# A change to a kernel

A Trainium2 kernel in raw Bass. Each change is traced through the code before it is run; then its result is given, and at the end why.

## The inputs

From the reference program:

~~~python
D_MODEL = 1024
BATCH = 1
SEQ = 256
DEPTH = 1
CHUNK = 64
EXPAND = 2
E_A = EXPAND * D_MODEL // 2
E_B = EXPAND * D_MODEL // 2
A_GROUPS = 8
A_BLOCK = 128
B_GROUPS = 8
CONV_WIDTH = 31
PLE_DIM = 256
NORM_EPS = 1e-6
LN_EPS = 1e-5
N_IN = 3 * E_A + 3 * E_B + 2 * D_MODEL
SPLIT_IDX = [E_A, 2 * E_A, 3 * E_A, 3 * E_A + E_B, 3 * E_A + 2 * E_B,
             3 * E_A + 3 * E_B, 3 * E_A + 3 * E_B + D_MODEL]
HEAD_DIM = 64
N_HEADS_A = 8
N_HEADS_B = 8
D_A = N_HEADS_A * HEAD_DIM
D_B = N_HEADS_B * HEAD_DIM
N_IDX_HEADS = 8
IDX_DIM = 64
D_RNN = 512
N_RNN_BLOCKS = 8
RNN_BLOCK = D_RNN // N_RNN_BLOCKS
CONV_WIDTH_2 = 4
LRU_C = 8.0
D_FF = 4 * D_MODEL
MOBA_BLOCK = 256
MOBA_TOPK = 3
DSA_MAX_TOPK = 256
Q_BLOCK = 128
N_BUCKETS = 32
MAX_DISTANCE = 128
N_BRANCHES = 3
N_ATTN_HEADS = N_HEADS_A + N_HEADS_B
EPS = 1e-6
NEG = -1e30
D_IN = sum(IN_SPLITS)
IN_OFFSETS = tuple(int(o) for o in np.cumsum(IN_SPLITS)[:-1])
_drawn_inputs = setup_inputs
def setup_inputs(seed=0):
    out = dict(first_inputs(seed))
    for name, value in second_inputs(seed + 1).items():
        if name != "x":
            out[name + "_2"] = value
    return out
def setup_inputs(seed=0):
    import zlib
    import numpy as np
    out = dict(_drawn_inputs(seed))
    spreads = {}
    factors = {'b_in': 3.315,
     'a_ln_g': 3.936,
     'a_ln_b': 6.404,
     'b_conv_b': 4.24,
     'b_gn_g': 3.392,
     'b_gn_b': 6.577,
     'ple_norm_g': 9.977,
     'b_r_2': 8.0,
     'b_i_2': 7.289,
     'a_bs': 2.895}
    for name, (base, spread) in spreads.items():
        noise = np.random.default_rng([zlib.crc32(name.encode()), seed]).standard_normal(out[name].shape)
        drawn = base * np.exp(spread * noise) if base else spread * noise
        out[name] = __import__('jax').numpy.asarray(drawn.astype(out[name].dtype))
    for name, factor in factors.items():
        out[name] = (out[name] * factor).astype(out[name].dtype)
    return out
~~~

## The kernel

This version passes the check below. Parts that the changes do not touch are left out, as marked.

~~~python
import numpy as np
import concourse.bass as bass
from concourse import mybir
from contextlib import ExitStack
F32 = mybir.dt.float32
F32R = mybir.dt.float32r
ALU = mybir.AluOpType
ACT = mybir.ActivationFunctionType
P = 128
S = 256
D = 1024
KD = D // P
NR = S // P
# ... lines 14 to 16 left out
DH = 64
# ... lines 18 to 25 left out
EPS = 1e-6
LN_EPS = 1e-5
IDX_SCALE = (HEADS ** -0.5) * (DH ** -0.5)
UW = 2048
SLOTS = 3
LRU_C = 8.0
C_BIN, C_NORM, C_CONVB, C_GNG, C_GNB, C_PLE, C_FIN, C_MIX = 0, 64, 72, 80, 88, 96, 104, 112
# ... lines 33 to 47 left out
UNITS = plan_units()
# ... lines 49 to 62 left out
POOL_WORDS = 1024
# ... lines 64 to 88 left out
def block_program(nc, I, onehot, causal, scratch, out):
    ctx = ExitStack()
    with ctx:
# ... lines 92 to 95 left out
        raw = sb("raw", [P, SLOTS, UW])
        whi = sb("whi", [P, SLOTS, UW], F32R)
        wlo = sb("wlo", [P, SLOTS, UW], F32R)
        a_parts = sb("a_parts", [P, 2, KD, S], F32R)
        a_hi, a_lo = a_parts[:, 0, :, :], a_parts[:, 1, :, :]
        b_hi, b_lo = sb("b_hi", [P, KD, S], F32R), sb("b_lo", [P, KD, S], F32R)
        c_hi, c_lo = sb("c_hi", [P, NT, S], F32R), sb("c_lo", [P, NT, S], F32R)
        x_res = sb("x_res", [P, NR, D])
        g_bc = sb("g_bc", [P, D])
        abc = sb("abc", [P, 3 * UW])
        x_rows = abc[:, 0:UW].rearrange("p (r n) -> p r n", r=NR)
        v_rows = x_rows
        mix = abc[:, 0:UW].rearrange("p (t s) -> p t s", t=KD)
        gate_a = mix
        xr = abc[:, UW:2 * UW].rearrange("p (r n) -> p r n", r=NR)
        u_act = abc[:, UW:2 * UW].rearrange("p (t s) -> p t s", t=KD)
        gate_b = u_act
        conv = abc[:, 2 * UW:3 * UW].rearrange("p (t s) -> p t s", t=KD)
        x_g = x_rows
        squared = abc[:, UW:3 * UW].rearrange("p (x q n) -> p x q n", x=2, q=4)
        gates2 = abc[:, :].rearrange("p (r n) -> p r n", r=NR)
        xcc = abc[:, 0:1024].rearrange("p (t s) -> p t s", t=NT)
        lru_r = abc[:, 1024:2048].rearrange("p (t s) -> p t s", t=NT)
        lru_i = abc[:, 2048:3072].rearrange("p (t s) -> p t s", t=NT)
# ... lines 120 to 127 stand in the diff
        ki = reg_d[:, 1024:1280]
        score = reg_d[:, 1280:1664]
        keep = reg_d[:, 1664:2048]
        z = [reg_d[:, 0:384], reg_d[:, 384:768]]
        reg_e = sb("reg_e", [P, UW])
# ... lines 133 to 140 left out
        x4_rows = reg_e[:, :].rearrange("p (r n) -> p r n", r=NR)
        reg_f = sb("reg_f", [P, UW])
        bias_v = reg_f[0:1, 0:1024]
        bias_rows = b_hi[:, 0:4, :].rearrange("p t s -> p (t s)")
# ... lines 145 to 151 left out
        reg_w = sb("reg_w", [P, UW])
# ... lines 153 to 157 left out
        fin_bc = reg_w[:, 0:1024]
# ... lines 159 to 190 left out
        ssq = sb("ssq", [P, NR])
        rinv = sb("rinv", [P, NR])
        rstd = sb("rstd", [P, NR])
        table_probe = sb("table_probe", [1, 1])
        bn = sb("bn", [P, NR, 4, 6])
        mv = sb("mv", [P, NR, 2])
        gs = r3_bc[0:NT, :]
        gr = c_hi[:, 2, :]
# ... lines 199 to 205 stand in the diff
        M = [ctx.enter_context(nc.psum_tensor(f"misc{i}", [P, 512], F32)) for i in range(4)] + [sums[:, 3, :]]
        merged_T = [M[3], M[0], M[1], M[2]]
        out_bank = [[U[2], U[0]], [U[1], M[4]]]
        wo_bank = [[U[WO[0] % SLOTS], U[WO[1] % SLOTS]], [U[WO[2] % SLOTS], M[4]]]
# ... lines 210 to 215 stand in the diff
            late_loaded consts hi_ready lo_ready multiplied act_drained dve_drained vchain achain
            ssq_ready rinv_ready rstd_ready xr_ready first_loaded first_hi first_lo in_hi
            in_lo xr_T xT_loaded pT_hi pT_lo wsT_sb rowsum_mm bs_ready
            h_ready tap conv_mean d_ready gsq_ready gvar_ready gstd_ready grcp_ready gbc_ready
            hn_ready silu_ready yb_ready stats_v vvar_ready vstd_ready vn_ready mixed y_a ya_hi
            ya_lo yb_hi yb_lo mg_hi mg_lo x1_hi x1_lo gate_sig
            b2_hi b2_lo rb_ready rcol_ready gfree dots
            relu_done sc_step bias_rows_T rv_ready heads_ready y_mm pool_lo_ready scratch_stored
# ... lines 224 to 230 stand in the diff
        loaded = [sems["loaded0"], sems["loaded1"], sems["loaded2"]]
        bias_loaded = [sems["bias_loaded0"], sems["bias_loaded1"]]
        bias_reloaded = [sems["bias_reloaded0"], sems["bias_reloaded1"]]
        Sm = sems
        block = ctx.enter_context(nc.Block())
        def unit_bank(c):
            return M[1] if c == FIRST["xc"] else U[c % SLOTS]
        def unit_words(c):
            kind = UNITS[c][0]
            return {"ple": 1024, "ple2": 1024}.get(kind, UW)
# ... lines 241 to 273 left out
        def slot3(ring, slot, k):
            return ring[:, slot, :].rearrange("p (k n) -> p k n", k=k)
# ... lines 276 to 287 left out
        def _(sy):
            for r in range(NR):
                sy.dma_start(x_rows[:, r, :], I["x"][0].rearrange("(r p) d -> r p d", p=P)[r]
                             ).then_inc(Sm[f"x_loaded{r}"], 16)
            def load(c):
                if c >= SLOTS:
                    sy.wait_ge(Sm["lo_ready"], lo_count(c - SLOTS))
                    if shared(c - SLOTS):
                        sy.wait_ge(Sm["pool_lo_ready"], pool_count(c - SLOTS))
                kind, j = UNITS[c]
                k = {"ple": 2, "ple2": 2, "pa2": 4, "pb2": 4, "pc2": 4}.get(kind, KD // 2 if kind in ROW_PAIRS + ROW_HALVES else KD)
                if kind == "ki":
                    dst = slot3(raw, c % SLOTS, KD)
                    sy.dma_start(dst[:, :, 0:DH + HEADS], w2[:, :, off2["ki"]:off2["ki"] + DH + HEADS]
# ... lines 302 to 304 left out
                if c == 0:
                    sy.dma_start(dst[:, 0:KD // 2, :], src[:, 0:KD // 2, :]).then_inc(Sm["first_loaded"], 16)
                    dst, src = dst[:, KD // 2:, :], src[:, KD // 2:, :]
                sy.dma_start(dst, src).then_inc(loaded[c % SLOTS], 16)
            for c in range(LOOP0):
                load(c)
                if c == 2:
                    sy.dma_start(vectors[:, 120:], I["vectors"][:, 120:]).then_inc(Sm["vec2_loaded"], 16)
                    sy.dma_start(wsT, I["ws_T"]).then_inc(Sm["early_loaded"], 16)
                    sy.dma_start(bs_bc, I["a_bs"][0].partition_broadcast(P)).then_inc(Sm["early_loaded"], 16)
                    sy.dma_start(bias_v, I["b_in"][:, 1024:2048]).then_inc(Sm["early_loaded"], 16)
                    sy.dma_start(pT_raw, I["p_T"]).then_inc(Sm["early_loaded"], 16)
                if c == 6:
                    sy.dma_start(x_res[:, :, :], I["x"][0].rearrange("(r p) d -> p r d", p=P)
                                 ).then_inc(Sm["xT_loaded"], 16)
                    sy.dma_start(g_bc[:, :], I["final_g"].partition_broadcast(P)).then_inc(Sm["xT_loaded"], 16)
                if c == FIRST["pb"] + 1:
                    sy.wait_ge(Sm["yb_ready"], 4)
                    sy.dma_start(causal_sb, causal).then_inc(Sm["late_loaded"], 16)
                    sy.dma_start(onehot_sb, onehot).then_inc(Sm["late_loaded"], 16)
                    sy.dma_start(relb_sb, I["rel_bias_2"]).then_inc(Sm["late_loaded"], 16)
                    sy.wait_ge(Sm["gfree"], 1)
                    for w, name in enumerate(("w_r_2", "w_i_2")):
                        for half in range(2):
                            sy.dma_start(w_gates[64 * half:64 * half + 64, w, :, 64 * half:64 * half + 64],
                                         I[name][0].rearrange("(t h) c d -> h c t d", h=2)[half]
                                         ).then_inc(Sm["late_loaded"], 16)
                if c == FIRST["wo"]:
                    sy.wait_ge(Sm["pv_mm"], 2 * HEADS)
                    sy.dma_start(fin_bc, I["final_norm_g_2"].partition_broadcast(P)).then_inc(Sm["late_loaded"], 16)
                if c == GATE[3]:
                    sy.wait_ge(Sm["scratch_stored"], 16)
                    load_bias(sy, 0)
                    load_bias(sy, 1)
            with sy.Fori(0, LOOP_PAIRS // PAIRS_A_TURN) as i:
                for q in range(PAIRS_A_TURN):
                    for half in range(2):
                        c = LOOP0 + 2 * q + half
                        sy.wait_ge(Sm["lo_ready"], 6 * i + lo_count(c - SLOTS))
                        if half == 0:
                            src = w_up[:, :, bass.ds(S * PAIRS_A_TURN * i + S * (q + 1), S)]
                            dst = slot3(raw, c % SLOTS, KD)
                        else:
                            src = w_down[:, bass.ds(PAIRS_A_TURN * i + q, 1), :, :].rearrange("p a k n -> p (a k) n")
                            dst = slot3(raw, c % SLOTS, 2)
                        sy.dma_start(dst, src).then_inc(loaded[c % SLOTS], 16)
# ... lines 351 to 361 stand in the diff
                gp.memset(t[:, :], val).then_inc(Sm["consts"], 1)
            gp.memset(sel_var[:, :, :], 0.0).then_inc(Sm["consts"], 1)
            gp.wait_ge(Sm["consts"], 4)
            gp.affine_select(out=ident[:, :], in_=ident[:, :], compare_op=ALU.not_equal, fill=1.0, base=0,
                             pattern=[[-1, P]], channel_multiplier=1).then_inc(Sm["consts"], 1)
# ... lines 367 to 377 left out
            for c in range(FIRST["out"]):
# ... lines 379 to 381 left out
                if shared(c):
                    gp.wait_ge(Sm["hi_ready"], c + 1)
                    for w0 in (0, POOL_WORDS) if pool_alone(c) else (POOL_WORDS,):
                        cols = slice(w0, w0 + POOL_WORDS)
                        gp.tensor_tensor(wlo[:, c % SLOTS, cols], raw[:, c % SLOTS, cols],
                                         whi[:, c % SLOTS, cols].bitcast(F32), ALU.subtract
# ... lines 388 to 404 left out
            for h in range(HEADS):
# ... lines 406 to 409 left out
                gp.tensor_tensor(bkm[h % 2][:, 0:S], bt, keep[:, 0:S], ALU.add).then_inc(Sm["bkm_ready"], 1)
                gp.tensor_tensor(bkm[h % 2][:, S:S + P], bt[:, P:S], keep[:, S:S + P], ALU.add
# ... lines 412 to 420 left out
        def _(act):
            chain = [0]
            def link(ins):
                chain[0] += 1
                ins.then_inc(Sm["achain"], 1)
                act.wait_ge(Sm["achain"], chain[0])
            act.dma_start(vec, I["vectors"][:, 0:120]).then_inc(Sm["vec_loaded"], 16)
            act.wait_ge(Sm["consts"], 6)
            act.activation(table_probe[:, :], ones[0:1, 0:1], ACT.Sqrt)
            def hi(c):
# ... lines 431 to 433 left out
                act.activation(ring_view(whi, c), ring_view(raw, c), ACT.Copy).then_inc(Sm["hi_ready"], 1)
# ... lines 435 to 438 left out
            act.activation(abc[:, 2 * UW + D:2 * UW + D + 512], x_rows[:, 1, 0:512], ACT.Square,
                           accum_out=fin_sq[:, 0:1]).then_inc(Sm["ssq_ready"], 1)
            act.wait_ge(Sm["rinv_ready"], 1)
            act.activation(rstd[:, :], rinv[:, :], ACT.Sqrt).then_inc(Sm["rstd_ready"], 1)
            act.wait_ge(Sm["first_loaded"], 16)
            act.activation(whi[:, 0, 0:UW // 2], raw[:, 0, 0:UW // 2], ACT.Copy).then_inc(Sm["first_hi"], 1)
            act.wait_ge(loaded[0], 16)
            act.activation(whi[:, 0, UW // 2:], raw[:, 0, UW // 2:], ACT.Copy).then_inc(Sm["hi_ready"], 1)
            act.wait_ge(Sm["vec_loaded"], 16)
            for k in range(KD):
# ... lines 449 to 452 left out
                act.activation(a_hi[:, k, :], M[k % 4][:, S * (k // 4):S * (k // 4) + S], ACT.Copy,
                               scale=vec[:, C_NORM + k:C_NORM + k + 1]).then_inc(Sm["in_hi"], 1)
                if k == 3:
                    hi(1)
            def drain_tiles(c, dst, func, col):
                act.wait_ge(Sm["multiplied"], c + 1)
                for n in range(2):
                    ins = act.activation(dst(n), U[c % SLOTS][:, S * n:S * n + S], func,
                                         bias=vec[:, col + n:col + n + 1])
# ... lines 462 to 473 left out
            def gn_square(b):
                act.wait_ge(Sm["d_ready"], 2 * (b + 1))
                act.activation(gn_sq, conv[:, 4 * b:4 * b + 4, :], ACT.Square).then_inc(Sm["gsq_ready"], 1)
            def gn_std(b):
                act.wait_ge(Sm["gvar_ready"], b + 1)
                act.activation(gs, M[2][0:NT, 0:S], ACT.Sqrt, bias=LN_EPS).then_inc(Sm["gstd_ready"], 1)
            def gn_silu(b):
                act.wait_ge(Sm["hn_ready"], 2 * (b + 1))
                for t in range(4 * b, 4 * b + 4):
                    act.activation(conv[:, t, :], conv[:, t, :], ACT.Silu, bias=vec[:, C_GNB + t:C_GNB + t + 1],
                                   scale=vec[:, C_GNG + t:C_GNG + t + 1]).then_inc(Sm["silu_ready"], 1)
            for c in range(1, FIRST["pa"] + 1):
# ... lines 486 to 513 left out
                if c == 4:
                    act.wait_ge(Sm["early_loaded"], 64)
                    act.activation(c_hi[:, 0:2, :], pT_raw, ACT.Copy).then_inc(Sm["pT_hi"], 1)
                    act.wait_ge(Sm["bv_zero"], 1)
                    act.activation(bias_hi, bias_v, ACT.Copy).then_inc(Sm["bv_hi"], 1)
                if c == FIRST["u"] + 1:
                    act.wait_ge(Sm["vvar_ready"], 1)
                    act.activation(rstd[:, :], rinv[:, :], ACT.Sqrt).then_inc(Sm["vstd_ready"], 1)
# ... lines 522 to 544 left out
            for j in range(4):
                hi(FIRST["pb"] + 2 + j)
                act.wait_ge(Sm["mg_added"], j + 1)
# ... lines 548 to 551 left out
            act.activation(sp[:, 1, :], sp[:, 0, :], ACT.Exp, scale=-1.0).then_inc(Sm["lam_exp"], 1)
            def squares(src, stat, at, done):
                p, r = at
                act.activation(squared[:, stat // 2, 2 * p + r, :], src[:, r, 512 * p:512 * p + 512], ACT.Square,
                               accum_out=square_sums[:, stat, p, r:r + 1]).then_inc(Sm[done], 1)
# ... lines 557 to 590 left out
            act.activation(r1_col[:, :], r1_sum[:, :], ACT.Sqrt).then_inc(Sm["r1_ready"], 1)
# ... lines 592 to 618 left out
            act.activation(r23_col[:, :, :], r23_sum[:, :, :], ACT.Sqrt).then_inc(Sm["r23_ready"], 1)
# ... lines 620 to 624 left out
            def exps(h):
                act.wait_ge(Sm["z_ready"], h + 1)
                for r, cols in ((1, slice(0, S)), (0, slice(S, S + P))):
                    act.activation(z[h % 2][:, cols], z[h % 2][:, cols], ACT.Exp, bias=nmx[:, h, r:r + 1],
                                   accum_out=rs[:, h, r:r + 1]).then_inc(Sm["exp_done"], 1)
            def copy_pT(h):
# ... lines 631 to 633 left out
                act.activation(pT[h % 2], M[2 + h % 2][:, 0:384], ACT.Copy).then_inc(Sm["pT_copied"], 1)
            def round_o(t):
                act.wait_ge(Sm["pv_mm"], 2 * (t + 1))
                act.activation(a_hi[:, t, :], M[4][:, S * (t % 2):S * (t % 2) + S], ACT.Copy
                               ).then_inc(Sm["o_hi"], 1)
            for c in range(FIRST["qi"] + 1, FIRST["pc2"] + 1):
# ... lines 640 to 643 left out
                if now == "g2" and n % 2:
# ... lines 645 to 648 left out
                    for r in range(NR):
                        act.activation(gates2[:, r, S * (n - 1):S * (n + 1)], U[(c - 1 + r) % SLOTS][:, :], ACT.Tanh,
                                       scale=rh_col[:, r:r + 1]).then_inc(Sm["act_drained"], 1)
# ... lines 652 to 658 left out
                if c == LRU_AT + 1:
                    for t in range(NT):
                        act.wait_ge(Sm["ri_ready"], t + 1)
                        act.activation(lru_r[:, t, :], M[t][:, 0:S], ACT.Sigmoid, bias=vec2[:, D_BR + t:D_BR + t + 1])
                        act.activation(lru_i[:, t, :], M[t][:, S:2 * S], ACT.Sigmoid,
                                       bias=vec2[:, D_BI + t:D_BI + t + 1]).then_inc(Sm["ri_act"], 1)
                if c == LRU_AT + 2:
                    for t in range(NT):
                        col = sp[:, 7, t:t + 1]
# ... lines 668 to 670 left out
                        act.activation(lru_a[:, t, :], lru_r[:, t, :], ACT.Exp, scale=col)
                        act.activation(lru_b[:, t, :], lru_r[:, t, :], ACT.Tanh, scale=col
                                       ).then_inc(Sm["lru_act"], 1)
                if c == LRU_AT + 5:
                    act.wait_ge(Sm["lru_dve"], 1)
                    act.activation(lru_b, lru_b, ACT.Sqrt, scale=-1.0).then_inc(Sm["lru_act"], 1)
                if c == SCAN_AT + 4:
                    act.wait_ge(Sm["lru_dve"], 4)
                    act.activation(c_hi[:, :, :], lru_a, ACT.Copy).then_inc(Sm["yc_hi"], 1)
# ... lines 680 to 689 left out
            for j in range(6):
                hi(FIRST["pc2"] + 3 + j)
                if j >= 4:
                    for n in (2 * (j - 4), 2 * (j - 4) + 1):
                        act.wait_ge(Sm["m2_T"], n + 1)
                        act.activation(b_hi[:, 2 * n:2 * n + 2, :], merged_T[n][:, :].rearrange("p (t s) -> p t s", t=2),
                                       ACT.Copy, scale=0.5).then_inc(Sm["m2_hi"], 1)
            mlp_gain = vec2[:, D_MLP:D_MLP + KD]
            for j in range(3):
                hi(WO[j] + 3)
            rounded(0, x4_T_bank, a_hi, mlp_gain, "x4_T", "x4_lo", "x4_hi")
            hi(WO[3] + 3)
# ... lines 702 to 708 stand in the diff
            act.activation(tmp[:, 0, :], U[UP0 % SLOTS][:, :], ACT.Relu).then_inc(Sm["act_drained"], 1)
            act.wait_ge(Sm["sq_up"], 1)
            act.activation(b_hi[:, 0:2, :], tmp[:, 1, :].rearrange("p (t s) -> p t s", t=2), ACT.Copy
                           ).then_inc(Sm["h_hi"], 1)
            def hi_at(slot, count_loaded, count_mult):
                act.wait_ge(loaded[slot], count_loaded)
                act.wait_ge(Sm["multiplied"], count_mult)
                act.activation(whi[:, slot, :], raw[:, slot, :], ACT.Copy).then_inc(Sm["hi_ready"], 1)
            def loop_body(i, last=False):
                for q in range(PAIRS_A_TURN):
                    for half in range(2):
                        c = LOOP0 + 2 * q + half
                        n = c + 2
                        if not (last and n > LOOP0 + 6):
                            hi_at(n % SLOTS, 32 * i + 16 * (n // SLOTS + 1), 6 * i + (n - SLOTS + 1))
                        if half == 1:
                            act.wait_ge(Sm["multiplied"], 6 * i + c)
                            act.wait_ge(Sm["h_lo"], 3 * i + q + 1)
                            act.activation(tmp[:, 0, :].rearrange("p (t s) -> p t s", t=2), sums[:, 2:4, S:2 * S],
                                           ACT.Copy).then_inc(Sm["act_drained"], 1)
                            act.wait_ge(Sm["sq_up"], 3 * i + q + 2)
                            b = 2 * ((q + 1) % 3)
                            act.activation(b_hi[:, b:b + 2, :], tmp[:, 1, :].rearrange("p (t s) -> p t s", t=2),
                                           ACT.Copy).then_inc(Sm["h_hi"], 1)
            with act.Fori(0, LOOP_PAIRS // PAIRS_A_TURN - 1) as i:
# ... lines 734 to 754 stand in the diff
            def link(ins):
                chain[0] += 1
                ins.then_inc(Sm["vchain"], 1)
                ve.wait_ge(Sm["vchain"], chain[0])
            def col(t, n):
                return t[:, n:n + 1]
            def lo(c):
# ... lines 762 to 764 left out
                dst, src, part = ring_view(wlo, c), ring_view(raw, c), ring_view(whi, c)
                if shared(c):
                    dst, src, part = (ap[:, 0:UW - POOL_WORDS] for ap in (dst, src, part))
                ve.tensor_tensor(dst, src, part.bitcast(F32), ALU.subtract).then_inc(Sm["lo_ready"], 1)
            def split_lo(dst, src, part, done):
                ve.tensor_tensor(dst, src, part.bitcast(F32), ALU.subtract).then_inc(Sm[done], 1)
# ... lines 771 to 773 left out
            link(ve.tensor_tensor_reduce(out=abc[:, 2 * UW + D + 512:3 * UW], in0=x_rows[:, 1, 512:D],
                                         in1=x_rows[:, 1, 512:D], scale=1.0, scalar=0.0, op0=ALU.mult, op1=ALU.add,
                                         accum_out=ssq[:, 1:2]))
            ve.wait_ge(Sm["ssq_ready"], 2)
            link(ve.tensor_tensor(ssq[:, 1:2], ssq[:, 1:2], fin_sq[:, 0:1], ALU.add))
            link(ve.tensor_scalar(rinv[:, :], ssq[:, :], 1.0 / D, EPS, ALU.mult, ALU.add))
            ve.reciprocal(rinv[:, :], rinv[:, :]).then_inc(Sm["rinv_ready"], 1)
            ve.wait_ge(Sm["rstd_ready"], 1)
            for r in range(NR):
                ve.tensor_scalar(xr[:, r, :], x_rows[:, r, :], rstd[:, r:r + 1], None, ALU.mult
                                 ).then_inc(Sm["xr_ready"], 1)
            def first_lo(half, done):
                cols = slice(UW // 2 * half, UW // 2 * half + UW // 2)
                ve.tensor_tensor(wlo[:, 0, cols], raw[:, 0, cols], whi[:, 0, cols].bitcast(F32), ALU.subtract
# ... lines 788 to 801 left out
            link(ve.tensor_tensor(fm[:, :], vec[:, C_FIN:C_FIN + KD], vec[:, C_MIX:C_MIX + KD], ALU.mult))
            taps = [0]
            def conv_taps(n):
                for _ in range(n):
# ... lines 806 to 814 left out
                    if k == 0:
                        ve.wait_ge(Sm["h_ready"], pair + 2)
                        ve.tensor_scalar(dst, h_pad[:, t, 0:S], col(w_conv, t), col(vec, C_CONVB + t),
                                         ALU.mult, ALU.add).then_inc(Sm["tap"], 1)
                    else:
                        ve.scalar_tensor_tensor(dst, h_pad[:, t, k:k + S], col(w_conv, k * KD + t), acc,
                                                ALU.mult, ALU.add).then_inc(Sm["tap"], 1)
# ... lines 822 to 848 left out
            for c in range(1, FIRST["pa"] + 1):
# ... lines 850 to 871 left out
                if kind == "v" and j == 3:
# ... lines 873 to 876 left out
                    ve.reciprocal(rinv[:, :], rinv[:, :]).then_inc(Sm["vvar_ready"], 1)
# ... lines 878 to 936 left out
            for j in range(4):
# ... lines 938 to 940 left out
                if j == 3:
                    ve.wait_ge(Sm["mg_added"], 1)
# ... lines 943 to 945 left out
                ve.tensor_tensor(tiles, tiles, two(tmp[:, j % 3, :]), ALU.add).then_inc(Sm["mg_added"], 1)
# ... lines 947 to 953 left out
            ve.scalar_tensor_tensor(sp[:, 0, :], lam, -1.0, lam, ALU.mult, ALU.max).then_inc(Sm["lam_abs"], 1)
# ... lines 955 to 966 left out
            def log_last():
# ... lines 968 to 970 left out
                ve.tensor_scalar(sp[:, 7, :], sp[:, 6, :], -LRU_C, None, ALU.mult).then_inc(Sm["lam_ready"], 1)
            def rows_added(dst, src, bank, at, half, whole, done):
                p, r = at
                if r == 0:
                    ve.wait_ge(Sm[half], p + 1)
                else:
                    ve.wait_ge(Sm["multiplied"], whole + 1)
                cols = slice(512 * p, 512 * p + 512)
                ve.tensor_tensor(dst[:, r, cols], src[:, r, cols], bank[:, :], ALU.add).then_inc(Sm[done], 1)
# ... lines 980 to 987 left out
            def x2_sum(p, r):
# ... lines 989 to 992 left out
                cols = slice(512 * p, 512 * p + 512)
                ve.tensor_tensor(x_res[:, r, cols], x_res[:, r, cols], tmp[:, n % 3, :], ALU.add
                                 ).then_inc(Sm["x2_rows"], 1)
            def xg_product(p, r):
                cols = slice(512 * p, 512 * p + 512)
# ... lines 998 to 1021 left out
            ve.reciprocal(r1_sum[:, :], r1_sum[:, :]).then_inc(Sm["r1_inv"], 1)
# ... lines 1023 to 1048 left out
            ve.reciprocal(r23_sum[:, :, :], r23_sum[:, :, :]).then_inc(Sm["r23_inv"], 1)
# ... lines 1050 to 1060 left out
            def score_step(h):
                ve.wait_ge(Sm["relu_done"], h + 1)
                for r, cols in ((1, slice(0, S)), (0, slice(S, S + P))):
# ... lines 1064 to 1067 left out
                    else:
                        ve.wait_ge(Sm["sc_step"], 2 * h - (r == 1))
                        ve.scalar_tensor_tensor(score[:, cols], relu_t[h % 2][:, cols], wi[:, r, h:h + 1],
                                                score[:, cols], ALU.mult, ALU.add).then_inc(Sm["sc_step"], 1)
            topk = [0]
            def top_rounds(n):
                for _ in range(n):
# ... lines 1075 to 1077 left out
                    for r, v in views:
                        ve.wait_ge(Sm["km_step"], 4 * i - (r == 1)) if i else ve.wait_ge(Sm["sc_step"], 18)
                        ve.max(top8[:, r, :], v).then_inc(Sm["km_step"], 1)
                    for r, v in views:
                        ve.wait_ge(Sm["km_step"], 4 * i + 2 - (r == 1))
                        ve.match_replace(v, top8[:, r, :], v, TAKEN).then_inc(Sm["km_step"], 1)
# ... lines 1084 to 1110 left out
            for c in range(FIRST["qi"] + 1, FIRST["pc2"] + 1):
# ... lines 1112 to 1123 left out
                elif kind == "ki":
# ... lines 1125 to 1128 left out
                    ve.tensor_copy(wiT, U[d % SLOTS][0:DH + HEADS, 0:S]).then_inc(Sm["dve_drained"], 1)
# ... lines 1130 to 1154 left out
                if c == IDX_AT + 4:
                    for r, cols in ((1, slice(0, S)), (0, slice(S, S + P))):
                        ve.wait_ge(Sm["sc_step"], 16)
                        ve.wait_ge(Sm["late_loaded"], 16 * 7)
                        ve.scalar_tensor_tensor(score[:, cols], score[:, cols], IDX_SCALE, causal_sb[:, cols],
                                                ALU.mult, ALU.add).then_inc(Sm["sc_step"], 1)
                if kind == "xc" and j == 1:
                    ve.wait_ge(Sm["xcc_ready"], 1)
                    ve.wait_ge(Sm["dve_drained"], drained_count(d))
                    for k in range(TAPS2):
                        for t in range(NT):
# ... lines 1166 to 1169 left out
                            else:
                                ve.wait_ge(Sm["xcc_ready"], NT * (k - 1) + t + 2)
                                ve.scalar_tensor_tensor(xcc[:, t, :], xc[:, t, k:k + S],
                                                        col(vec2, D_CW2 + NT * k + t), xcc[:, t, :], ALU.mult,
                                                        ALU.add).then_inc(Sm["xcc_ready"], 1)
                if TOP_AT <= c < TOP_AT + 4:
                    top_rounds(KEEP // 8 // 4)
                if c == TOP_AT + 4:
                    ve.wait_ge(Sm["km_step"], 4 * (KEEP // 8))
# ... lines 1179 to 1219 left out
            for n in range(6):
# ... lines 1221 to 1223 left out
                cols = slice(2 * S * j, 2 * S * j + 2 * S)
                for half in range(2):
# ... lines 1226 to 1232 left out
                    ins = ve.scalar_tensor_tensor(dst, by, 1.0, src[:, :], ALU.add, ALU.mult)
                    if half == 0:
# ... lines 1235 to 1238 left out
                if kind != "pc2":
                    for half in range(2):
                        if half == 0:
# ... lines 1242 to 1244 left out
                        ins = ve.tensor_tensor(merged_rows[:, half, cols], merged_rows[:, half, cols], tmp[:, half, :],
                                               ALU.add)
                        if kind == "pb2":
                            link(ins)
                        else:
                            ins.then_inc(Sm["mg_added"], 1)
# ... lines 1251 to 1257 left out
            def x4_sum(p, r):
                rows_added(x4_rows, x_res, wo_bank[p][r], (p, r), "wo_half", WO[2 + p], "x4_ready")
# ... lines 1260 to 1272 left out
            link(ve.tensor_scalar(rinv[:, :], ssq[:, :], 1.0 / D, EPS, ALU.mult, ALU.add))
            ve.reciprocal(rr[:, 0, :], rinv[:, :]).then_inc(Sm["r4_ready"], 1)
            act0 = drained_count(UP0)
            def square_lo(count, slot):
                ve.wait_ge(Sm["h_hi"], count)
                split_lo(b_lo[:, 2 * slot:2 * slot + 2, :], two(tmp[:, 1, :]), b_hi[:, 2 * slot:2 * slot + 2, :],
# ... lines 1279 to 1282 left out
            def relu_squares(drained, summed, count, slot):
                ve.wait_ge(Sm["act_drained"], drained)
                ve.tensor_tensor(two(tmp[:, 0, :]), sums[:, 2:4, 0:S], two(tmp[:, 0, :]), ALU.add
# ... lines 1286 to 1289 left out
                square_lo(count, slot)
            def loop_body(i, last=False):
                for q in range(PAIRS_A_TURN):
                    for half in range(2):
                        c = LOOP0 + 2 * q + half
                        if half == 1:
                            relu_squares(3 * i + (act0 + q + 1), 3 * i + (q + 1), 3 * i + (q + 2), (q + 1) % 3)
                        n = c + 2
                        if not (last and n > LOOP0 + 6):
                            ve.wait_ge(Sm["hi_ready"], 6 * i + (n + 1))
                            ve.tensor_tensor(wlo[:, n % SLOTS, :], raw[:, n % SLOTS, :],
                                             whi[:, n % SLOTS, :].bitcast(F32), ALU.subtract
                                             ).then_inc(Sm["lo_ready"], 1)
            with ve.Fori(0, LOOP_PAIRS // PAIRS_A_TURN - 1) as i:
                loop_body(i)
# ... lines 1305 to 1327 stand in the diff
                return pe.transpose(dst, src[:, r, P * k:P * k + P], ident[:, :])
            def begin(c):
                pe.wait_ge(Sm["lo_ready"], lo_count(c))
                if shared(c):
                    pe.wait_ge(Sm["pool_lo_ready"], pool_count(c))
# ... lines 1333 to 1347 left out
            def product(dst, stationary, moving, kt, first=True, last=True):
                for k in range(kt):
                    (sh, sl), (mh, ml) = stationary(k), moving(k)
                    pe.matmul(dst, sh, mh, start=first and k == 0, stop=False)
                    pe.matmul(dst, sh, ml, start=False, stop=False)
                    ins = pe.matmul(dst, sl, mh, start=False, stop=last and k == kt - 1)
                return ins
            def weights(slot, kt, n0, n1):
                h, l = slot3w(whi, slot, kt), slot3w(wlo, slot, kt)
                return lambda k: (h[:, k, n0:n1], l[:, k, n0:n1])
            def slot3w(ring, slot, kt):
                words = UW if kt != 2 else 1024
                return ring[:, slot, 0:words].rearrange("p (k n) -> p k n", k=kt)
# ... lines 1361 to 1364 left out
            def columns(c, h, l, kt=KD, t0=0, between=None):
                begin(c)
                for n in range(2):
                    if n == 1 and between is not None:
                        between()
                    ins = product(unit_bank(c)[:, S * n:S * n + S], weights(c % SLOTS, kt, P * n, P * n + P),
                                  tiles(h, l, t0), kt)
                ins.then_inc(Sm["multiplied"], 1)
            def arriving(units, h, l, arrive, early=6, between=None, after=-1, at=None, begin=begin):
                def tile_products(c, k):
                    hs, ls = slot3w(whi, c % SLOTS, KD), slot3w(wlo, c % SLOTS, KD)
                    for n in range(2):
                        dst, cols = U[c % SLOTS][:, S * n:S * n + S], slice(P * n, P * n + P)
                        pe.matmul(dst, hs[:, k, cols], h[:, k, :], start=k == 0 and n == 0, stop=False,
                                  skip_group_check=True)
                        pe.matmul(dst, ls[:, k, cols], h[:, k, :], start=False, stop=False, skip_group_check=True)
                        arrive(k, 1)
                        ins = pe.matmul(dst, hs[:, k, cols], l[:, k, :], start=False, stop=k == KD - 1,
                                        skip_group_check=True)
# ... lines 1384 to 1396 left out
            def arrival(hi_done, lo_done, tiles_each=1, before=0):
                def arrive(k, part):
                    pe.wait_ge(Sm[lo_done if part else hi_done], before + k // tiles_each + 1)
                return arrive
            def rows_out(c, h, l, bias=None):
                half = UNITS[c][1] % 2
# ... lines 1403 to 1423 left out
            def first_arrive(k, part):
# ... lines 1425 to 1428 left out
                pe.wait_ge(Sm["in_lo" if part else "in_hi"], k + 1)
# ... lines 1430 to 1591 left out
            def values(t):
                v, head = (vb, 2 * t) if t < PAIRS // 2 else (va, 2 * t - HEADS)
                cols = [slice(DH * (head + n), DH * (head + n) + DH) for n in range(2)]
# ... lines 1595 to 1612 left out
            for c in range(FIRST["ki"], FIRST["pc2"]):
# ... lines 1614 to 1620 left out
                else:
                    columns(c, b_hi, b_lo, between=norm_broadcast if c == FIRST["xc"] else None)
# ... lines 1623 to 1644 left out
            def merged_rows_T(j):
                pe.wait_ge(Sm["mg_added"], 4 + 2 * j + 2)
# ... lines 1647 to 1652 left out
            def branch(c, h, l, t0, between=None):
# ... lines 1654 to 1656 left out
                for r, bank in enumerate((U[c % SLOTS], M[c % SLOTS])):
                    ins = product(bank[:, :], row_tiles(h, l, r, t0), weights(c % SLOTS, 4, 0, 2 * S), 4)
# ... lines 1659 to 1673 left out
            def x4_turned(p):
                pe.wait_ge(Sm["x4_ready"], 2 * p + 2)
                turned(x4_rows, p, x4_T_bank, "x4_T")
            pe.wait_ge(Sm["m2_lo"], 2)
            pe.wait_ge(Sm["dve_drained"], drained_count(FIRST["pa2"]))
            rows_half(WO[0], wo_bank[0], b_hi, b_lo)
            merged_rows_T(1)
            pe.wait_ge(Sm["dve_drained"], drained_count(FIRST["pa2"] + 1))
            rows_half(WO[1], wo_bank[1], b_hi, b_lo)
            pe.wait_ge(Sm["m2_lo"], 4)
            rows_half(WO[2], wo_bank[0], b_hi, b_lo, "wo_half")
            rows_half(WO[3], wo_bank[1], b_hi, b_lo, "wo_half", between=lambda: x4_turned(0))
            def up_block(slot):
                for n in range(2):
                    bank, wt = sums[:, 2 + n, :], weights(slot, KD, P * n, P * n + P)
                    for k in range(KD):
                        wh, wl = wt(k)
                        pe.matmul(bank.rearrange("p (b s) -> p b s", b=2), wh, a_parts[:, :, k, :], start=k == 0,
                                  stop=False, skip_group_check=True)
# ... lines 1693 to 1698 stand in the diff
                r, half = divmod(n, 2)
                rows, cols = slice(P * r, P * r + P), slice(512 * half, 512 * half + 512)
                for k in range(2):
                    hh, hl = b_hi[:, h0 + k, rows], b_lo[:, h0 + k, rows]
                    pe.matmul(M[n][:, :], hh, wh[:, k, cols], start=first and k == 0, stop=False,
                              skip_group_check=True)
                    pe.matmul(M[n][:, :], hl, wh[:, k, cols], start=False, stop=False, skip_group_check=True)
                    ins = pe.matmul(M[n][:, :], hh, wl[:, k, cols], start=False, stop=last and k == 1,
                                    skip_group_check=True)
                if last:
                    ins.then_inc(Sm["y_mm"], 1)
                return ins
            def down_block(slot, h0, first):
                for n in range(2 * NR):
                    ins = down_quarter(slot, h0, n, first=first)
                ins.then_inc(Sm["multiplied"], 1)
            def last_two_downs(slot, last_slot, h0, last_h0):
                for n in (0, 1, 2):
                    down_quarter(slot, h0, n)
                pe.wait_ge(Sm["lo_ready"], lo_count(len(UNITS) - 1))
# ... lines 1719 to 1727 stand in the diff
                    c = LOOP0 + 2 * q
                    pe.wait_ge(Sm["lo_ready"], 6 * i + lo_count(c))
                    if not (first and q == 0):
                        pe.wait_ge(Sm["up_summed"], 3 * i + q)
                    up_block(c % SLOTS)
                    pe.wait_ge(Sm["lo_ready"], 6 * i + lo_count(c + 1))
                    pe.wait_ge(Sm["h_lo"], 3 * i + (q + 1))
                    if last and q == PAIRS_A_TURN - 1:
                        last_two_downs((c + 1) % SLOTS, (len(UNITS) - 1) % SLOTS, 2 * q, 2 * (LOOP_PAIRS % 3))
                    else:
                        down_block((c + 1) % SLOTS, 2 * q, first and q == 0)
            pairs(0, first=True)
            with pe.Fori(1, LOOP_PAIRS // PAIRS_A_TURN - 1) as i:
                pairs(i)
            pairs(LOOP_PAIRS // PAIRS_A_TURN - 1, last=True)
# ... lines 1743 to 1760 left out
def kernel(**inputs):
# ... lines 1762 to 1773 left out
    out = nc.dram_tensor("out", [1, S, D], F32, kind="ExternalOutput").ap()
# ... lines 1775 to 1777 left out
~~~

## The check

Each version is built for the chip and then run in the instruction-level simulator with its race detector on. The run must end, and the outputs must be finite and agree with the reference within bounds. A version can fail by a data race, a semaphore race, a deadlock, NaN or inf, wrong values, a read of memory that it has not written, or a refusal by the build. The simulator fills memory that was never written with NaN and refuses most reads of bytes that still belong to an earlier tile.

## Change 1, to the kernel above

~~~diff
--- before.py
+++ after.py
@@ -120,8 +120,8 @@
         lru_a = abc[:, 3072:4096].rearrange("p (t s) -> p t s", t=NT)
         lru_b = abc[:, 4096:5120].rearrange("p (t s) -> p t s", t=NT)
         y_rows = abc[:, 0:UW].rearrange("p (r n) -> p r n", r=NR)
-        y_sq = abc[:, UW:UW + D]
-        y_g = abc[:, 2 * UW:2 * UW + D].rearrange("p (r n) -> p r n", r=NR)
+        y_sq = abc[:, UW:2 * UW].rearrange("p (r n) -> p r n", r=NR)
+        y_g = abc[:, 2 * UW:3 * UW].rearrange("p (r n) -> p r n", r=NR)
         reg_d = sb("reg_d", [P, KD * (S + PAD)])
         h_pad = reg_d[:, :].rearrange("p (t s) -> p t s", t=KD)
         qi = reg_d[:, 0:1024].rearrange("p (t s) -> p t s", t=NT)
@@ -199,7 +199,8 @@
         sel_bc = c_lo[:, 2:4, :].rearrange("p a (t m) -> p (a t) m", m=P)
         wiT = r8_bc[0:DH + HEADS, :]
         sp = sb("sp", [P, 8, NT])
-        fin_sq = sp[:, 0, :]
+        fin_sq = sp[:, 0:2, :].rearrange("p a b -> p (a b)")
+        fin_bias = sp[:, 2, :]
         mx, nmx, rs, rr = (r3_bc[:, 32 * n:32 * n + 32].rearrange("p (h r) -> p h r", r=NR) for n in range(4))
         sums = ctx.enter_context(nc.psum_tensor("sums", [P, 4, 512], F32))
         U = [sums[:, i, :] for i in range(SLOTS)]
@@ -210,6 +211,8 @@
         x1_T_bank = [M[2], M[3], M[2], M[3]]
         x2_T_bank = [M[0], M[1], M[2], M[3]]
         x4_T_bank = [M[3], M[0], M[1], M[2]]
+        fin_parts = [(0, 0, 512), (0, 512, D), (1, 0, 512), (1, 512, 768), (1, 768, D)]
+        own_gain, by_vector = 256, 640
         def turned_tile(banks, k):
             return banks[2 * (k // 4) + k % 2][:, S * (k // 2 % 2):S * (k // 2 % 2) + S]
         names = """loaded0 loaded1 loaded2 wiT_ready wi_T wi_ready x_loaded0 x_loaded1 vec_loaded vec2_loaded early_loaded
@@ -224,7 +227,7 @@
             bias_loaded0 bias_loaded1 xcc_ready ri_ready ri_act lru_act lru_dve yc_act
             km_ready bkm_ready s_mm z_ready exp_done p_ready t_mm pT_copied pv_mm o_hi o_lo yc_hi
             yc_lo m2_hi m2_lo x4_hi x4_lo r4_ssq r4_ready sq_up h_hi h_lo fin_y
-            fin_ssq fin_inv fin_std fin_out fin_act fin_g stored bias_reloaded0 bias_reloaded1 mg_added km_step
+            fin_ssq fin_inv fin_std fin_out fin_act fin_g fin_bias fin_part most_mm stored bias_reloaded0 bias_reloaded1 mg_added km_step
             mx_ready up_summed x3_ready u_gated sel_ready branch_half m2_T out_half x1_rows x1_T x1_sq r1_inv r1_ready gate_half ple_scaled x2_rows x2_T x2_sq xg_rows xg_sq
             r23_inv r23_ready diag_ready rbc_T wo_half x4_T x4_ready bv_zero bv_hi bv_lo mix_ready lam_abs lam_exp lam_ready""".split()
         sems = {n: sem(n) for n in names}
@@ -351,11 +354,12 @@
             c = LOOP0 + 2 * LOOP_PAIRS
             sy.wait_ge(Sm["lo_ready"], lo_count(c - SLOTS))
             sy.dma_start(slot3(raw, c % SLOTS, 2), w_down[:, FF // S - 1, :, :]).then_inc(loaded[c % SLOTS], 16)
-            for r in range(NR):
-                sy.wait_ge(Sm["fin_out"], r + 1)
-                sy.dma_start(out[0].rearrange("(r p) d -> r p d", p=P)[r][:, 0:512], y_rows[:, r, 0:512]
-                             ).then_inc(Sm["stored"], 16)
-            sy.wait_ge(Sm["stored"], 16 * 2 * NR)
+            out_rows = out[0].rearrange("(r p) d -> r p d", p=P)
+            sy.wait_ge(Sm["fin_act"], 1)
+            sy.dma_start(out_rows[0], y_rows[:, 0, :]).then_inc(Sm["stored"], 16)
+            sy.wait_ge(Sm["fin_out"], 2)
+            sy.dma_start(out_rows[1][:, 0:by_vector], y_rows[:, 1, 0:by_vector]).then_inc(Sm["stored"], 16)
+            sy.wait_ge(Sm["stored"], 16 * 3)
         @block.gpsimd
         def _(gp):
             for t, val in ((ident, 0.0), (ones, 1.0), (o128, 1.0 / P)):
@@ -702,7 +706,7 @@
             rounded(1, x4_T_bank, a_hi, mlp_gain, "x4_T", "x4_lo", "x4_hi")
             act.wait_ge(Sm["x4_ready"], 4)
             for r in range(NR):
-                act.activation(y_sq, x4_rows[:, r, :], ACT.Square, accum_out=ssq[:, r:r + 1]
+                act.activation(y_sq[:, 0, :], x4_rows[:, r, :], ACT.Square, accum_out=ssq[:, r:r + 1]
                                ).then_inc(Sm["r4_ssq"], 1)
                 act.wait_ge(Sm["r4_ssq"], r + 1)
             act.wait_ge(Sm["multiplied"], UP0 + 1)
@@ -734,21 +738,33 @@
                 loop_body(i)
             loop_body(LOOP_PAIRS // PAIRS_A_TURN - 1, last=True)
             act.activation(table_probe[:, :], ones[0:1, 0:1], ACT.Sqrt)
-            for r in range(NR):
-                for half in range(2):
-                    n = 2 * r + half
-                    act.wait_ge(Sm["fin_y"], n + 1)
-                    act.activation(y_sq[:, 512 * half:512 * half + 512], y_rows[:, r, 512 * half:512 * half + 512],
-                                   ACT.Square, accum_out=fin_sq[:, n:n + 1]).then_inc(Sm["fin_ssq"], 1)
-                act.wait_ge(Sm["fin_inv"], r + 1)
-                act.activation(rstd[:, r:r + 1], rinv[:, r:r + 1], ACT.Sqrt).then_inc(Sm["fin_std"], 1)
-                act.wait_ge(Sm["fin_std"], r + 1)
-                act.wait_ge(Sm["fin_g"], r + 1)
-                act.activation(y_rows[:, r, 512:1024], y_g[:, r, :], ACT.Copy, scale=rstd[:, r:r + 1]
-                               ).then_inc(Sm["fin_act"], 1)
-                act.wait_ge(Sm["fin_act"], r + 1)
-                act.dma_start(out[0].rearrange("(r p) d -> r p d", p=P)[r][:, 512:1024], y_rows[:, r, 512:1024]
-                              ).then_inc(Sm["stored"], 16)
+            def fin_square(n):
+                r, c0, c1 = fin_parts[n]
+                act.wait_ge(Sm["fin_y"], n + 1)
+                act.activation(y_sq[:, r, c0:c1], y_rows[:, r, c0:c1], ACT.Square, accum_out=fin_sq[:, n:n + 1]
+                               ).then_inc(Sm["fin_ssq"], 1)
+            def fin_root(r, last, biases):
+                act.wait_ge(Sm["fin_ssq"], last + 1)
+                act.wait_ge(Sm["fin_bias"], biases)
+                act.activation(rstd[:, r:r + 1], fin_sq[:, last:last + 1], ACT.Sqrt, scale=1.0 / D,
+                               bias=fin_bias[:, r:r + 1]).then_inc(Sm["fin_std"], 1)
+            fin_square(0)
+            fin_square(1)
+            fin_root(0, 1, 1)
+            act.wait_ge(Sm["fin_inv"], 1)
+            act.wait_ge(Sm["fin_g"], 2)
+            act.activation(y_rows[:, 0, :], y_g[:, 0, :], ACT.Copy, scale=rinv[:, 0:1]).then_inc(Sm["fin_act"], 1)
+            fin_square(2)
+            fin_square(3)
+            fin_square(4)
+            fin_root(1, 4, 3)
+            act.wait_ge(Sm["fin_inv"], 2)
+            act.wait_ge(Sm["fin_g"], 3)
+            act.activation(y_rows[:, 1, by_vector:], y_g[:, 1, by_vector:], ACT.Copy, scale=rinv[:, 1:2]
+                           ).then_inc(Sm["fin_act"], 1)
+            act.wait_ge(Sm["fin_act"], 2)
+            act.dma_start(out[0].rearrange("(r p) d -> r p d", p=P)[1][:, by_vector:], y_rows[:, 1, by_vector:]
+                          ).then_inc(Sm["stored"], 16)
         @block.vector
         def _(ve):
             chain = [0]
@@ -1305,23 +1321,52 @@
             loop_body(LOOP_PAIRS // PAIRS_A_TURN - 1, last=True)
             ve.wait_ge(Sm["r4_ready"], 1)
             ve.wait_ge(Sm["late_loaded"], 16 * 8)
-            for r in range(NR):
-                for half in range(2):
-                    n, cols = 2 * r + half, slice(512 * half, 512 * half + 512)
-                    ve.wait_ge(Sm["y_mm"], n + 1)
-                    ve.scalar_tensor_tensor(y_rows[:, r, cols], M[n][:, :], rr[:, 0, r:r + 1],
-                                            x4_rows[:, r, cols], ALU.mult, ALU.add).then_inc(Sm["fin_y"], 1)
-                ve.wait_ge(Sm["fin_y"], 2 * r + 2)
-                ve.tensor_tensor(y_g[:, r, :], y_rows[:, r, 512:1024], fin_bc[:, 512:1024], ALU.mult
+            def fin_sum(n):
+                r, c0, c1 = fin_parts[n]
+                q = 2 * r + c0 // 512
+                if n == 3:
+                    ve.wait_ge(Sm["fin_part"], 1)
+                ve.wait_ge(Sm["y_mm"], n + 1)
+                bank, rest = (M[q], x4_rows) if n < 3 else (U[n - 3], y_rows)
+                ve.scalar_tensor_tensor(y_rows[:, r, c0:c1], bank[:, 0:c1 - c0], rr[:, 0, r:r + 1],
+                                        rest[:, r, c0:c1], ALU.mult, ALU.add).then_inc(Sm["fin_y"], 1)
+            def fin_gain(r, c0, c1, sums):
+                ve.wait_ge(Sm["fin_y"], sums)
+                ve.tensor_tensor(y_g[:, r, c0:c1], y_rows[:, r, c0:c1], fin_bc[:, c0:c1], ALU.mult
                                  ).then_inc(Sm["fin_g"], 1)
-                ve.wait_ge(Sm["fin_ssq"], 2 * r + 2)
-                link(ve.tensor_tensor(ssq[:, r:r + 1], fin_sq[:, 2 * r:2 * r + 1], fin_sq[:, 2 * r + 1:2 * r + 2],
-                                      ALU.add))
-                link(ve.tensor_scalar(rinv[:, r:r + 1], ssq[:, r:r + 1], 1.0 / D, EPS, ALU.mult, ALU.add))
-                ve.reciprocal(rinv[:, r:r + 1], rinv[:, r:r + 1]).then_inc(Sm["fin_inv"], 1)
+            def fin_recip(r):
                 ve.wait_ge(Sm["fin_std"], r + 1)
-                ve.scalar_tensor_tensor(y_rows[:, r, 0:512], y_rows[:, r, 0:512], rstd[:, r:r + 1],
-                                        fin_bc[:, 0:512], ALU.mult, ALU.mult).then_inc(Sm["fin_out"], 1)
+                ve.reciprocal(rinv[:, r:r + 1], rstd[:, r:r + 1]).then_inc(Sm["fin_inv"], 1)
+            fin_sum(0)
+            fin_gain(0, 0, 512, 1)
+            fin_sum(1)
+            ve.wait_ge(Sm["fin_ssq"], 1)
+            ve.tensor_scalar(fin_bias[:, 0:1], fin_sq[:, 0:1], 1.0 / D, EPS, ALU.mult, ALU.add
+                             ).then_inc(Sm["fin_bias"], 1)
+            fin_gain(0, 512, D, 2)
+            fin_recip(0)
+            ve.wait_ge(Sm["most_mm"], 1)
+            ve.scalar_tensor_tensor(y_rows[:, 1, 512:D], M[3][:, :], rr[:, 0, 1:2], x4_rows[:, 1, 512:D], ALU.mult,
+                                    ALU.add).then_inc(Sm["fin_part"], 1)
+            fin_sum(2)
+            fin_sum(3)
+            fin_sum(4)
+            ve.wait_ge(Sm["fin_ssq"], 3)
+            ve.tensor_scalar(fin_bias[:, 2:3], fin_sq[:, 2:3], 1.0 / D, EPS, ALU.mult, ALU.add
+                             ).then_inc(Sm["fin_bias"], 1)
+            fin_gain(1, 512, D, 5)
+            ve.wait_ge(Sm["fin_bias"], 2)
+            ve.wait_ge(Sm["fin_ssq"], 4)
+            ve.scalar_tensor_tensor(fin_bias[:, 1:2], fin_sq[:, 3:4], 1.0 / D, fin_bias[:, 2:3], ALU.mult, ALU.add
+                                    ).then_inc(Sm["fin_bias"], 1)
+            fin_gain(1, own_gain, 512, 5)
+            fin_recip(1)
+            ve.wait_ge(Sm["fin_inv"], 2)
+            ve.scalar_tensor_tensor(y_rows[:, 1, 0:own_gain], y_rows[:, 1, 0:own_gain], rinv[:, 1:2],
+                                    fin_bc[:, 0:own_gain], ALU.mult, ALU.mult).then_inc(Sm["fin_out"], 1)
+            ve.wait_ge(Sm["fin_g"], 4)
+            ve.tensor_scalar(y_rows[:, 1, own_gain:by_vector], y_g[:, 1, own_gain:by_vector], rinv[:, 1:2], None,
+                             ALU.mult).then_inc(Sm["fin_out"], 1)
         @block.tensor
         def _(pe):
             def rows_T(src, k, r, dst):
@@ -1693,6 +1738,14 @@
                         ins = pe.matmul(bank[:, 0:S], wl, a_hi[:, k, :], start=False, stop=k == KD - 1,
                                         skip_group_check=True)
                 ins.then_inc(Sm["multiplied"], 1)
+            def last_part(slot, h0, n):
+                wh = whi[:, slot, :].rearrange("p (k n) -> p k n", k=2)
+                wl = wlo[:, slot, :].rearrange("p (k n) -> p k n", k=2)
+                r, c0, c1 = fin_parts[n]
+                bank, rows = U[n - 3][:, 0:c1 - c0], slice(P * r, P * r + P)
+                ins = product(bank, lambda k: (b_hi[:, h0 + k, rows], b_lo[:, h0 + k, rows]),
+                              lambda k: (wh[:, k, c0:c1], wl[:, k, c0:c1]), 2)
+                ins.then_inc(Sm["y_mm"], 1)
             def down_quarter(slot, h0, n, first=False, last=False):
                 wh = whi[:, slot, :].rearrange("p (k n) -> p k n", k=2)
                 wl = wlo[:, slot, :].rearrange("p (k n) -> p k n", k=2)
@@ -1719,9 +1772,10 @@
                 pe.wait_ge(Sm["h_lo"], LOOP_PAIRS + 1)
                 for n in (0, 1):
                     down_quarter(last_slot, last_h0, n, last=True)
-                down_quarter(slot, h0, 3)
-                for n in (2, 3):
-                    down_quarter(last_slot, last_h0, n, last=True)
+                down_quarter(slot, h0, 3).then_inc(Sm["most_mm"], 1)
+                down_quarter(last_slot, last_h0, 2, last=True)
+                for n in (3, 4):
+                    last_part(last_slot, last_h0, n)
             arriving([UP0], a_hi, a_lo, arrival("x4_hi", "x4_lo"), early=4, between=lambda: x4_turned(1), at=2)
             def pairs(i, first=False, last=False):
                 for q in range(PAIRS_A_TURN):
~~~

### Trace

1. Hunks in order.
   - `y_sq`, `y_g`: views of `abc` grow to words 2048:4096 and 4096:6144, two rows each.
   - `fin_sq` becomes eight words of `sp` rows 0 and 1; `fin_bias` is `sp` row 2.
   - `fin_parts` has five parts; `own_gain, by_vector = 256, 640`.
   - Semaphores `fin_bias`, `fin_part`, `most_mm` are added.
   - Sync queue: two output stores, final wait `16 * 3`.
   - Scalar: the x4 squares use `y_sq[:, 0, :]`; the final block becomes `fin_square`/`fin_root`.
   - Vector: final block rewritten.
   - Tensor: `last_part` into U[0] and U[1]; new order in `last_two_downs`.

2. Views. `abc` is `3 * UW` = 6144 words, so `y_g` ends exactly at its end. `y_rows` takes 0:2048, `y_sq` 2048:4096, `y_g` 4096:6144: disjoint. The newly covered words 3072:4096 and 5120:6144 carried `lru_a` and `gates2` earlier. Could an old access still be running? The first final write follows `y_mm`, whose matmuls wait on `h_lo` at `LOOP_PAIRS + 1`. That stands behind the MLP input, the x4 rows and all the branch gating. The chain orders them.

3. `sp` is [P, 8, NT] with NT = 4, as `[:, 1024:2048]` split by 256 columns gives. The merge of rows 0 and 1 is contiguous, eight columns; indices 0 to 4 are used. The startup uses of `fin_sq[:, 0:1]` keep their address. The later lam uses of `sp` rows 0, 1 and up end with the recurrent branch. `fin_bias` columns 0, 1, 2 fit in four.

4. PSUM banks. `sums` has four banks and M[0..3] are four more: eight. `last_part` writes `U[n - 3][:, 0:256]`, banks `sums[0]` and `sums[1]`. In the loop, `up_block` writes only `sums[:, 2 + n, :]`, and the readers take `sums[:, 2:4, ...]`. Could U[0] or U[1] still be read as the UP0 bank? That ReLU read precedes the first `sq_up` and `h_hi`, hence `h_lo`, before the first down product. It is closed.

5. Tensor order by hand. `slot` quarters 0, 1, 2 run; after the two waits, the last unit's quarters 0 and 1 give `y_mm` 1 and 2. Then `down_quarter(slot, h0, 3)` gives `most_mm` 1: `last` is false, so its returned instruction has no other increment. The last unit's quarter 2 gives `y_mm` 3, and `last_part` 3 and 4 give 4 and 5. M[3] holds every unit but the last, and nothing writes it after `most_mm`. The increment rides on the matmul, and the Trainium skill's TensorE page says matmuls complete in program order.

6. Is reading M[3] without a `stop=True` a fault? The Trainium skill's PSUM page says `last_mm` has no observable effect and allows a synchronised read of a partial sum. These matmuls carry `skip_group_check=True`. The read is legal as far as that page goes.

7. `last_part` arithmetic. `product` starts the bank at k = 0 and stops at k = 1, two k tiles, with `b_hi[:, h0 + k, rows]` and row slice 128:256. Columns 512:768 and 768:1024 index `wh`, which is viewed as two by 1024. Each output is 256 fp32 wide, inside one bank. `lo_ready` for the last unit and `h_lo` were waited on earlier on the same queue. Each of U[0] and U[1] holds one group, so one group's start clears no other group's bits.

8. Vector sums. n = 0, 1, 2 give q = 0, 1, 2, matching M[0], M[1], M[2] with `x4_rows`. The partial stores M[3]·rr + x4 into row 1, 512:1024, after `most_mm`. n = 3 waits `fin_part` 1 and `y_mm` 4, then adds U[0]·rr to `y_rows` in place; n = 4 does 768:1024 with U[1], after the same wait on the same queue. The sum is x4 + rr·(M[3] + last unit), the full value. Each instruction has one PSUM tensor input; `rr` is an SBUF pointer scalar. Meanwhile the matmuls write other banks, so no collision appears.

9. Row 0 handshake. `fin_y` 1 → square 0 → `fin_ssq` 1 → bias 0 = sq0/D + EPS → `fin_bias` 1. `fin_y` 2 → square 1 → `fin_ssq` 2. `fin_root(0, 1, 1)` waits for both and takes the root of sq1/D + bias 0: correct. `fin_std` 1 → reciprocal → `fin_inv` 1. The Copy also waits `fin_g` 2, covering both halves of `y_g` row 0. Its write over `y_rows` row 0 follows both squares, through `fin_ssq` 2, and both gain reads. The Sync queue stores after `fin_act` 1.

10. Row 1 handshake. Squares 2, 3, 4 follow `fin_y` 3, 4, 5. Bias 2 waits `fin_ssq` 3. Bias 1 waits `fin_bias` 2 and `fin_ssq` 4 and is sq3/D + bias 2. The root waits `fin_ssq` 5 and `fin_bias` 3 and adds sq4/D. All of 512 + 256 + 256 columns are counted. Could the two engines wait in a circle? Vector reaches `fin_bias` 3 needing only squares 2 and 3, and those need only sums 2 and 3, already issued. It blocks next on `fin_std` 2, which Scalar reaches. No cycle forms.

11. Row 1 outputs. Scalar writes 640:1024 from `y_g` after `fin_g` 3, which is gain 512:1024. Vector writes 0:256 in place after `fin_inv` 2, hence after every square. It writes 256:640 from `y_g` after `fin_g` 4, covering gain 256:512. Does that overwrite bytes another engine reads? Square 3 read 512:768 and finished before `fin_std` 2; the gains are Vector's own, covered by `fin_g`. The writers meet at 640 without overlap, so 1024 columns are filled.

12. Stores. The Sync queue waits `fin_out` 2, both from Vector in order, and stores 0:640; Scalar waits `fin_act` 2 and stores 640:1024. Three DMAs of 16 make 48, which the last wait asks for, so sharing `stored` is unambiguous. `rinv` and `rstd` columns are rewritten after `r4_ready`, once their old readers are done.

13. Operands and counts. The Sqrt takes an immediate scale and a [P, 1] SBUF bias, as the skill's ScalarE page permits. The visible semaphore names number roughly 150 to 160 with the three added, below the 256 on the core, of which some are reserved. `x4_rows`, `fin_bc` (`late_loaded` 128) and `rr` are written before their reads.

14. The riskiest new access is Vector's read of M[3] between products; `most_mm` on its last matmul, with later products moved to U[0] and U[1], closes it. Nothing found stands as a fault, and a pass is expected. The remaining doubt is in omitted lines around bank or buffer reuse.

Verdict before the run: it passes the check (chance of passing: 91 in 100).

### Result

The version passed the check. It also gave the right result on a Trainium2 chip.

## Why change 1 passed

A near version failed with a data race:

~~~text
PsumBankConflict: PSUM bank conflict (core 0): DVE READ(misc3) and the earlier PE WRITE(misc3) both use PSUM bank 7, partitions 0-31, and nothing orders them: the earlier instruction is PE instruction #4563 and engine DVE is only synchronized with PE instructions through #4557.
Prior Instruction I-7730 :  PE Matmult out=[dt.float32@misc3_set+256:[[512, 128], [1, 256]]] in=[dt.float32r@s_wlo_set+5888:[[6144, 128], [1, 256]], dt.float32r@s_b_hi_set+384:[[2048, 128], [1, 128]]] start_tensor_calc=False stop_tensor_calc=True tile_size=(128, 128) tile_position=(0, 0)  update:S[y_mm]++1
[cut]
~~~

From that version to this one (the hunks that bear on the fault; one other is left out):

~~~diff
--- before.py
+++ after.py
@@ -1325,7 +1325,10 @@
                 r, c0, c1 = fin_parts[n]
                 q = 2 * r + c0 // 512
+                if n == 3:
+                    ve.wait_ge(Sm["fin_part"], 1)
                 ve.wait_ge(Sm["y_mm"], n + 1)
-                ve.scalar_tensor_tensor(y_rows[:, r, c0:c1], M[q][:, c0 % 512:c0 % 512 + c1 - c0], rr[:, 0, r:r + 1],
-                                        x4_rows[:, r, c0:c1], ALU.mult, ALU.add).then_inc(Sm["fin_y"], 1)
+                bank, rest = (M[q], x4_rows) if n < 3 else (U[n - 3], y_rows)
+                ve.scalar_tensor_tensor(y_rows[:, r, c0:c1], bank[:, 0:c1 - c0], rr[:, 0, r:r + 1],
+                                        rest[:, r, c0:c1], ALU.mult, ALU.add).then_inc(Sm["fin_y"], 1)
             def fin_gain(r, c0, c1, sums):
                 ve.wait_ge(Sm["fin_y"], sums)
@@ -1343,4 +1346,7 @@
             fin_gain(0, 512, D, 2)
             fin_recip(0)
+            ve.wait_ge(Sm["most_mm"], 1)
+            ve.scalar_tensor_tensor(y_rows[:, 1, 512:D], M[3][:, :], rr[:, 0, 1:2], x4_rows[:, 1, 512:D], ALU.mult,
+                                    ALU.add).then_inc(Sm["fin_part"], 1)
             fin_sum(2)
             fin_sum(3)
@@ -1733,15 +1739,23 @@
                                         skip_group_check=True)
                 ins.then_inc(Sm["multiplied"], 1)
-            def down_quarter(slot, h0, n, first=False, last=False, part=slice(0, 512)):
+            def last_part(slot, h0, n):
+                wh = whi[:, slot, :].rearrange("p (k n) -> p k n", k=2)
+                wl = wlo[:, slot, :].rearrange("p (k n) -> p k n", k=2)
+                r, c0, c1 = fin_parts[n]
+                bank, rows = U[n - 3][:, 0:c1 - c0], slice(P * r, P * r + P)
+                ins = product(bank, lambda k: (b_hi[:, h0 + k, rows], b_lo[:, h0 + k, rows]),
+                              lambda k: (wh[:, k, c0:c1], wl[:, k, c0:c1]), 2)
+                ins.then_inc(Sm["y_mm"], 1)
+            def down_quarter(slot, h0, n, first=False, last=False):
                 wh = whi[:, slot, :].rearrange("p (k n) -> p k n", k=2)
                 wl = wlo[:, slot, :].rearrange("p (k n) -> p k n", k=2)
                 r, half = divmod(n, 2)
-                rows, cols = slice(P * r, P * r + P), slice(512 * half + part.start, 512 * half + part.stop)
+                rows, cols = slice(P * r, P * r + P), slice(512 * half, 512 * half + 512)
                 for k in range(2):
                     hh, hl = b_hi[:, h0 + k, rows], b_lo[:, h0 + k, rows]
-                    pe.matmul(M[n][:, part], hh, wh[:, k, cols], start=first and k == 0, stop=False,
+                    pe.matmul(M[n][:, :], hh, wh[:, k, cols], start=first and k == 0, stop=False,
                               skip_group_check=True)
-                    pe.matmul(M[n][:, part], hl, wh[:, k, cols], start=False, stop=False, skip_group_check=True)
-                    ins = pe.matmul(M[n][:, part], hh, wl[:, k, cols], start=False, stop=last and k == 1,
+                    pe.matmul(M[n][:, :], hl, wh[:, k, cols], start=False, stop=False, skip_group_check=True)
+                    ins = pe.matmul(M[n][:, :], hh, wl[:, k, cols], start=False, stop=last and k == 1,
                                     skip_group_check=True)
                 if last:
@@ -1759,8 +1773,8 @@
                 for n in (0, 1):
                     down_quarter(last_slot, last_h0, n, last=True)
-                down_quarter(slot, h0, 3)
+                down_quarter(slot, h0, 3).then_inc(Sm["most_mm"], 1)
                 down_quarter(last_slot, last_h0, 2, last=True)
-                down_quarter(last_slot, last_h0, 3, last=True, part=slice(0, S))
-                down_quarter(last_slot, last_h0, 3, last=True, part=slice(S, 2 * S))
+                for n in (3, 4):
+                    last_part(last_slot, last_h0, n)
             arriving([UP0], a_hi, a_lo, arrival("x4_hi", "x4_lo"), early=4, between=lambda: x4_turned(1), at=2)
             def pairs(i, first=False, last=False):
~~~

The riskiest place is the Vector engine's early read of row 1's second half while the Tensor engine still has products to issue. It holds because that half is split over banks. `M[3]` receives every unit but the last and is finished by `down_quarter(slot, h0, 3).then_inc(Sm["most_mm"], 1)`. Vector reads it only after `ve.wait_ge(Sm["most_mm"], 1)`. The last unit's share goes to `U[0]` and `U[1]` through `last_part`, and `fin_sum(3)` and `fin_sum(4)` wait for `y_mm` 4 and 5, each for its own bank.

The near version put both column halves of the last product into `M[3]`. Its part-3 read waited for `y_mm` 4, the first half, while the second half's matmuls wrote the same bank. The message shows this: DVE reads misc3, the PE write is to `misc3_set+256` with `update:S[y_mm]++1`, and DVE is synchronized only through #4557 against #4563. Six matmuls separate them, which is one half's product (two k tiles, three matmuls each).

The deciding rule is in the PSUM page and the message: engines must be ordered per bank and quadrant; disjoint columns do not help.

The trace in hindsight. The forecast was right. Steps 4, 5 and 8 decided it: separate banks, `most_mm` on the last matmul into `M[3]`, one wait per part. Step 8's "the matmuls write other banks" is the sentence the near version would have failed. The result settles, for the simulator, the doubts over the partial read in step 6 and reuse of U[0] in step 4. Step 2's "The chain orders them" and step 3's claim that the lam uses end earlier rested partly on left-out lines, as did step 12's on `rinv` and `rstd` readers; the run bears them out. The chip run gave the right result.

To carry over. When a matmul result is drained in column pieces while later pieces are still being multiplied, check that each piece has its own PSUM bank, since a semaphore per piece does not order a read against a later write to the same bank.
